# A change to a kernel

A Trainium2 kernel in Tile. Each change is traced through the code before it is run; then its result is given, and at the end why.

## The inputs

From the reference program:

~~~python
D_MODEL = 1024
BATCH = 1
SEQ = 1024
DEPTH = 2
GRID_W = 64
CTX_LEN = 256
N_MIXERS = 2
D_FF = 4 * D_MODEL
CONV_W = 3
ML_HEADS = 8
ML_DV = D_MODEL // ML_HEADS
ML_DQK = ML_DV // 2
ML_QK_COLS = 2 * ML_HEADS * ML_DQK
ML_QKV_COLS = ML_QK_COLS + ML_HEADS * ML_DV
ML_PROJ_COLS = ML_QKV_COLS + ML_HEADS * ML_DV
ML_CHUNK = 128
EPS = 1e-6
N_CONV_LAYERS = (DEPTH + N_MIXERS - 1) // N_MIXERS
N_MLSTM_LAYERS = DEPTH // N_MIXERS
kernel_name = 'hybrid_shortconv_mlstm_dit'
_drawn_inputs = setup_inputs
def setup_inputs(seed: int = 0) -> dict:
    key = jax.random.key(seed)
    ks = jax.random.split(key, 20)
    f32 = jnp.float32
    def nrm(k, shape, fan_in):
        return jax.random.normal(k, shape, f32) * (fan_in ** -0.5)
    x = jax.random.normal(ks[0], (BATCH, SEQ, D_MODEL), f32)
    c = jax.random.normal(ks[1], (BATCH, D_MODEL), f32)
    ctx = jax.random.normal(ks[2], (BATCH, CTX_LEN, D_MODEL), f32)
    c_ctx = jax.random.normal(ks[3], (D_MODEL,), f32)
    norm_w = 1.0 + 0.02 * jax.random.normal(ks[4], (DEPTH, 4, D_MODEL), f32)
    mod_w = nrm(ks[5], (DEPTH, D_MODEL, 6 * D_MODEL), D_MODEL)
    mod_b = 0.01 * jax.random.normal(ks[6], (DEPTH, 6 * D_MODEL), f32)
    mlp_w1 = nrm(ks[7], (DEPTH, D_MODEL, D_FF), D_MODEL)
    mlp_w2 = nrm(ks[8], (DEPTH, D_FF, D_MODEL), D_FF)
    conv_w_in = nrm(ks[9], (N_CONV_LAYERS, D_MODEL, 3 * D_MODEL), D_MODEL)
    conv_w = nrm(ks[10], (N_CONV_LAYERS, CONV_W, D_MODEL), CONV_W)
    conv_w_out = nrm(ks[11], (N_CONV_LAYERS, D_MODEL, D_MODEL), D_MODEL)
    ml_w_qkvo = nrm(ks[12], (N_MLSTM_LAYERS, D_MODEL, ML_PROJ_COLS), D_MODEL)
    ml_w_if = nrm(ks[13], (N_MLSTM_LAYERS, 2, D_MODEL, 2 * ML_HEADS), D_MODEL)
    ig_b = 0.1 * jax.random.normal(ks[14], (N_MLSTM_LAYERS, 2, ML_HEADS), f32)
    fg_b = jnp.linspace(3.0, 6.0, ML_HEADS, dtype=f32) + 0.1 * jax.random.normal(ks[15], (N_MLSTM_LAYERS, 2, ML_HEADS), f32)
    ml_b_if = jnp.concatenate([ig_b, fg_b], axis=-1)
    ml_norm_w = 1.0 + 0.02 * jax.random.normal(ks[16], (N_MLSTM_LAYERS, ML_HEADS * ML_DV), f32)
    ml_w_out = nrm(ks[17], (N_MLSTM_LAYERS, ML_HEADS * ML_DV, D_MODEL), ML_HEADS * ML_DV)
    return {'x': x, 'c': c, 'ctx': ctx, 'c_ctx': c_ctx, 'norm_w': norm_w, 'mod_w': mod_w, 'mod_b': mod_b,
            'mlp_w1': mlp_w1, 'mlp_w2': mlp_w2, 'conv_w_in': conv_w_in, 'conv_w': conv_w,
            'conv_w_out': conv_w_out, 'ml_w_qkvo': ml_w_qkvo, 'ml_w_if': ml_w_if, 'ml_b_if': ml_b_if,
            'ml_norm_w': ml_norm_w, 'ml_w_out': ml_w_out}
def setup_inputs(seed=0):
    import zlib
    import numpy as np
    out = dict(_drawn_inputs(seed))
    spreads = {}
    factors = {}
    for name, (base, spread) in spreads.items():
        noise = np.random.default_rng([zlib.crc32(name.encode()), seed]).standard_normal(out[name].shape)
        drawn = base * np.exp(spread * noise) if base else spread * noise
        out[name] = __import__('jax').numpy.asarray(drawn.astype(out[name].dtype))
    for name, factor in factors.items():
        out[name] = (out[name] * factor).astype(out[name].dtype)
    return out
~~~

## The kernel

This version passes the check below. Parts that the changes do not touch are left out, as marked.

~~~python
from contextlib import ExitStack
import concourse.bass as bass
import concourse.tile as tile
from concourse import mybir
from concourse.masks import make_identity
from concourse._compat import with_exitstack
F32 = mybir.dt.float32
F32R = mybir.dt.float32r
AF = mybir.ActivationFunctionType
ALU = mybir.AluOpType
PSUM = bass.MemoryType.PSUM
P = 128
D = 1024
KD = D // P
CTX = 256
SEQ = 1024
TOK = CTX + SEQ
NT = TOK // P
NCT = CTX // P
DFF = 4096
EPS = 1e-6
HEADS = 8
PASSES = ((0, 0), (0, 1), (1, 0))
C_NORM = 0
C_MODB = 64
C_CONV = 160
C_MLN = 184
C_C = 192
C_GB = 208
N_COLS = 209
# ... lines 31 to 50 left out
):
    nc = tc.nc
    pool = lambda name, **kw: tc.tile_pool(name=name, reuse_waits="tile", **kw)
    cpool = ctx.enter_context(pool("const", bufs=1))
    ident = cpool.tile([P, P], F32, name="ident")
    make_identity(nc, ident)
    cols = cpool.tile([P, N_COLS], F32, name="cols")
    nc.sync.dma_start(cols, cols_in)
    sel = cpool.tile([4, 2], F32, name="sel")
    nc.vector.tensor_add(sel, ident[0:4, 0:4:2], ident[0:4, 1:4:2])
    mhalf = cpool.tile([P, 8], F32, name="mhalf")
    nc.gpsimd.memset(mhalf, -0.5)
    AB = cpool.tile([P, 2, 2, 2, 2, 8], F32, name="AB")
    hold = {}
    def new_hT(es):
        hold["hT"] = es.enter_context(pool("hT", bufs=1, side="right")).tile([P, KD, 2, TOK], F32R, name="hT")
# ... lines 67 to 71 left out
    w_d = tc.dram_tile([2, HEADS, SEQ], F32, name="w_d")
# ... lines 73 to 76 left out
    ringA = ctx.enter_context(pool("ringA", bufs=1))
    small = ctx.enter_context(pool("small", bufs=4))
    acc = ctx.enter_context(pool("acc", bufs=6, space=PSUM))
    tp = ctx.enter_context(pool("tp", bufs=2, space=PSUM))
    NA = 8
    ring = {"n": 0, "slots": []}
    def set_ring(extra=None, n=0, first=0):
        ring["slots"] = [(ringA, i) for i in range(NA)] + [(extra, NA + i) for i in range(n)]
        ring["n"] = first
    def slot(shape):
        pl, i = ring["slots"][ring["n"] % len(ring["slots"])]
        ring["n"] += 1
        return pl.tile(shape, F32R, tag=f"w{i}", name=f"w{i}")
    def split(src, n):
        w = [slot([P, n]) for _ in range(2)]
        nc.scalar.copy(w[0], src)
        nc.vector.tensor_sub(w[1], src, w[0].bitcast(F32))
        return w
    def load_w(src, rp=rawp):
        n = src.shape[-1]
        raw = rp.tile([P, 1024], F32, tag="raw", name="raw")[:, 0:n]
        nc.sync.dma_start(raw, src)
        return split(raw, n)
    def piece(src):
        w = slot([P, 2, 512])
        nc.scalar.copy(w[:, 0], src)
        nc.vector.tensor_sub(w[:, 1], src, w[:, 0].bitcast(F32))
        return w
    def mm_feat(ps, w, t0, n):
        for k in range(KD):
            for i, (a, b) in enumerate(PASSES):
                nc.tensor.matmul(
                    ps,
                    w[a][:, k * P : (k + 1) * P],
                    hold["hT"][:, k, b, t0 : t0 + n],
                    start=(k == 0 and i == 0),
                    stop=(k == KD - 1 and i == 2),
                )
    sig = small.tile([P, 16], F32, tag="sig", name="sig", bufs=1)
    nc.scalar.activation(sig, cols[:, C_C : C_C + 16], AF.Sigmoid)
    sil = cpool.tile([P, 16], F32, name="sil")
    nc.vector.tensor_mul(sil, sig, cols[:, C_C : C_C + 16])
    c4 = cpool.tile([P, KD, 4], F32R, name="c4")
    sil4 = cpool.tile([P, KD, 4], F32, name="sil4")
    nc.gpsimd.memset(sil4, 0.0)
    DIRECT = (0, 1, 2, 3)
# ... lines 123 to 127 left out
    def mod_cols(l, p, src, nv, tp):
# ... lines 129 to 136 left out
        cc = small.tile([P, 2, 8], F32, tag="cc", name="cc", bufs=2)
# ... lines 138 to 141 left out
        g = small.tile([P, 2, 8], F32, tag="cc", name="g", bufs=2)
        nc.vector.tensor_mul(g[:, 0:nv], cc[:, 0:nv], nw)
        pt = tp.tile([P, 512], F32, tag="tp", name="pg")
        nc.tensor.transpose(pt[0 : 8 * nv, 0:P], g[:, 0:nv].rearrange("p v k -> p (v k)"), ident)
        gr = small.tile([16, P], F32, tag="gr", name="gr", bufs=1)
        nc.scalar.copy(gr[0 : 8 * nv], pt[0 : 8 * nv, 0:P])
        nc.sync.dma_start(gate_d[l, n, 0:nv].rearrange("v (k c) -> (v k) c", c=P), gr[0 : 8 * nv])
    def mod_chunk(kk, tp, P0, rps):
        srcs = [mod0[kk, :, h * 1024 : (h + 1) * 1024] for h in range(2)]
        ps = tp.tile([P, 512], F32, tag="tp", name="mod")
        if kk in DIRECT:
            ws = [rps[h].tile([P, 1024], F32, tag="raw", name="raw") for h in range(2)]
# ... lines 154 to 168 left out
        row = P0.tile([4, 256], F32, tag="row", name="row")
# ... lines 170 to 177 left out
        cc = small.tile([P, 2], F32, tag="cc0", name="cc0", bufs=2)
        nc.vector.tensor_add(cc, ps[:, 258:260], mb(1))
        nc.vector.scalar_tensor_tensor(AB[:, 0, 0, 0, :, kk], cc, 1.0, nw, ALU.add, ALU.mult)
    def mod_dve(l, p, tp, MD):
        nv = 2 if l == 0 or p < 2 else 1
        ac = [MD.tile([P, D], F32, tag=f"macc{v}", name="macc") for v in range(nv)]
        for k in range(KD):
            raw = MD.tile([P, D], F32, tag="mraw", name="mraw", bufs=2)
# ... lines 186 to 192 left out
        mc = small.tile([P, 2, 8], F32, tag="mc", name="mc", bufs=2)
        def column(v):
            for h in range(2):
                pt = tp.tile([P, 512], F32, tag="tp", name="pm")
                for k in range(4):
                    kk = 4 * h + k
                    nc.tensor.transpose(pt[:, k * P : (k + 1) * P], ac[v][:, kk * P : (kk + 1) * P], ident)
                nc.vector.reduce_sum(
                    mc[:, v, 4 * h : 4 * h + 4], pt.rearrange("p (k c) -> p k c", c=P), axis=mybir.AxisListType.X
                )
            if v == nv - 1:
                mod_cols(l, p, mc[:, 0:nv], nv, tp)
        return [lambda v=v: column(v) for v in range(nv)]
    def rstd_of(ss, n, scale=1.0 / D):
        r = small.tile([P, 8], F32, tag="rstd", name="rstd", bufs=8)
        nc.gpsimd.tensor_scalar(r[:, 0:n], ss, scale, EPS, ALU.mult, ALU.add)
        nc.gpsimd.tensor_tensor(r[:, 0:n], r[:, 0:n], mhalf[:, 0:n], ALU.pow)
        return r
    def unit(xt, xn, jk):
        ss = small.tile([P, 1], F32, tag="ss", name="ss")
        nc.scalar.activation(jk, xt, AF.Square, accum_out=ss)
        r = rstd_of(ss, 1)
        nc.vector.tensor_scalar(xn, xt, r[:, 0:1], None, ALU.mult)
    def pre_norm(xts, xns, junk, t, l, n, T, tp):
# ... lines 217 to 219 left out
        W = nt * P
# ... lines 221 to 223 left out
        def rest(tp=tp, tag="tp"):
            for k0 in range(0, KD, per):
                pt = tp.tile([P, 512], F32, tag=tag, name="pt")
                val = T.tile([P, per, W], F32, tag="val", name="val")
                for k in range(per):
                    for i, xn in enumerate(xns):
                        o = k * W + i * P
                        nc.tensor.transpose(pt[:, o : o + P], xn[:, (k0 + k) * P : (k0 + k + 1) * P], ident)
                for k in range(per):
                    nc.scalar.activation(
                        val[:, k],
                        pt[:, k * W : (k + 1) * W],
                        AF.Identity,
                        scale=AB[:, l, n, 0, v, k0 + k : k0 + k + 1],
                        bias=AB[:, l, n, 1, v, k0 + k : k0 + k + 1],
                    )
                hh = hold["hT"][:, k0 : k0 + per, :, T0 : T0 + W]
                nc.vector.tensor_copy(hh[:, :, 0], val)
                nc.vector.tensor_sub(hh[:, :, 1], val, hh[:, :, 0].bitcast(F32))
        return rest
    def post_norm(ys, xsrc, G, T, tt):
        xt = T.tile([P, D], F32, tag="xt", name="xt")
        nc.sync.dma_start(xt, xsrc)
        ss = small.tile([P, 2], F32, tag="ss2", name="ss2")
        for h in range(2):
            nc.scalar.activation(tt[:, h * 512 : (h + 1) * 512], ys[h], AF.Square, accum_out=ss[:, h : h + 1])
        s1 = small.tile([P, 1], F32, tag="ss", name="s1")
# ... lines 251 to 257 left out
    class Gates:
        def __init__(self, T, l, n):
            self.T, self.l, self.n, self.v = T, l, n, None
        def __call__(self, t):
            v = 1 if t < NCT else 0
            if v != self.v:
                self.v = v
                self.G = self.T.tile([P, D], F32, tag="G", name="G", bufs=1)
                nc.sync.dma_start(self.G, gate_d[self.l, self.n, v].partition_broadcast(P))
            return self.G
    PIECE = {1: 0, 2: 1, 4: 2, 5: 3, 6: 4, 7: 5, 3: 6}
    def sums(a11, a12, a21, a22, S):
        nc.vector.tensor_add(S[0], a21, a22)
        nc.vector.tensor_sub(S[1], S[0], a11)
        nc.vector.tensor_sub(S[2], a11, a21)
        nc.vector.tensor_sub(S[3], a12, S[1])
    def pre_norm2(xns, t, l, tp):
        v = 1 if t < NCT else 0
        def rest(A, c0, pl, tag, m):
            for k0 in range(0, 4, m):
                val, S = [pl.tile([P, 4, m, P], F32, tag=tag, name=nm) for nm in ("val2", "S2")]
                for kk in range(m):
                    pt = tp.tile([P, 512], F32, tag="tp", name="pt2")
                    for j in range(2):
                        k = k0 + kk + 4 * j
                        for i in range(2):
                            o = (2 * j + i) * P
                            nc.tensor.transpose(pt[:, o : o + P], xns[i][:, k * P : (k + 1) * P], ident)
                    for j in range(2):
                        k = k0 + kk + 4 * j
                        nc.scalar.activation(
                            val[:, 1:3, kk] if j else val[:, 0::3, kk],
                            pt[:, j * 256 : (j + 1) * 256].rearrange("p (i c) -> p i c", c=P),
                            AF.Identity,
                            scale=AB[:, l, 1, 0, v, k : k + 1],
                            bias=AB[:, l, 1, 1, v, k : k + 1],
                        )
                sums(val[:, 0], val[:, 1], val[:, 3], val[:, 2], [S[:, i] for i in range(4)])
                for src, i0, n in ((val, 0, 3), (S, 3, 4)):
                    d = A[:, i0 : i0 + n, :, k0 : k0 + m, c0 : c0 + P]
                    nc.scalar.copy(d[:, :, 0], src[:, 0:n])
                    nc.vector.tensor_sub(d[:, :, 1], src[:, 0:n], d[:, :, 0].bitcast(F32))
        return rest
    def out_proj(l, zsrc, held, wsrc, tiles, xsrc, xdst, T, X, Z, acc, tp, G, A, early):
        ws = [load_w(wsrc[k * P : (k + 1) * P, :]) for k in range(KD)]
        later, xns, left = None, [], []
        for t in tiles:
            zs = Z.tile([P, 2, KD, P], F32R, tag="zs", name="zs")
            last = held(t)
            nz = KD - len(last)
            zt = (Z if l else rawp).tile([P, nz * P if l else 1024], F32, tag="zt" if l else "raw", name="zt")
# ... lines 309 to 314 left out
            ps = [acc.tile([P, 512], F32, tag="acc", name=f"op{h}") for h in range(2)]
# ... lines 316 to 327 left out
            tt = X.tile([P, D], F32, tag="xn", name="tt", bufs=4)
# ... lines 329 to 331 left out
            ss = small.tile([P, 1], F32, tag="ss", name="ss")
# ... lines 333 to 345 left out
    NQ = DFF // P // 2
    def up_weights(l, q, M):
        raw = []
        for j in range(2):
            r = rawp.tile([P, 1024], F32, tag="raw", name="raw")
# ... lines 351 to 353 left out
        t2, t3 = [M.tile([P, 512], F32, tag="tw", name="tw", bufs=2) for _ in range(2)]
# ... lines 355 to 366 left out
    def up_group(l, q, w, A, n, c0, M, acc):
        def prod(ps, i, first):
            for k in range(4):
                for j, (a, b) in enumerate(PASSES):
                    nc.tensor.matmul(
                        ps,
                        w[i][:, a, k * P : (k + 1) * P],
                        A[:, PIECE[i], b, k, :],
                        start=(first and k == 0 and j == 0),
                        stop=(k == 3 and j == 2),
                        skip_group_check=not first,
                    )
        bank = lambda nm: acc.tile([P, 512], F32, tag="acc", name=nm)[:, 0:n]
        st = M.tile([P, 7, n], F32, tag="st7", name="st7")
        r11, r12, r22, c21, u2 = [st[:, i] for i in (0, 1, 2, 5, 6)]
        X, Y, Z, W = bank("psX"), bank("psY"), bank("psZ"), bank("psW")
        add = nc.vector.tensor_add
# ... lines 384 to 406 left out
    def down_sums(l, k, M):
        r = []
        for j in range(2):
            r.append(M.tile([P, 1024], F32, tag=f"rw{j}", name="rw", bufs=1))
            nc.sync.dma_start(r[j], w2[l, (2 * k + j) * P : (2 * k + j + 1) * P, :])
        (b11, b12), (b21, b22) = [(x[:, 0:512], x[:, 512:1024]) for x in r]
        t3 = M.tile([P, 512], F32, tag="tw", name="t3", bufs=2)
# ... lines 414 to 420 left out
        nc.sync.dma_start(t_d[l, k, :, 0:2], r[1].rearrange("p (a b) -> p a b", a=2))
    def mlp_up(l, As, sX, left, acc):
        (A0, n0), (A1, n1) = As
        with pool("M0", bufs=1, side="right") as M:
# ... lines 425 to 438 left out
    def mlp_down(l, pairs, xsrc, finish, T, H, Y, acc, G):
        NP = len(pairs)
        quarter = lambda nm: Y.tile([P, NP, 512], F32, name=nm)
        p1, u2, u4, c22 = quarter("p1"), quarter("u2"), quarter("u4"), quarter("c22")
        def w_piece(i, k):
            row = lambda j: w2[l, (2 * k + j) * P : (2 * k + j + 1) * P, :]
            src = {1: row(0)[:, 0:512], 2: row(1)[:, 0:512], 3: row(1)[:, 512:1024]}
            r = rawp.tile([P, 1024], F32, tag="raw", name="raw2")[:, 0:512]
            nc.sync.dma_start(r, src[i] if i in src else t_d[l, k, :, {4: 0, 6: 1, 5: 2, 7: 3}[i]])
            return piece(r)
        def h_piece(src, shape):
            n = shape[0] * (shape[1] if len(shape) > 1 else 1)
            r = H.tile([P, NP * P], F32, tag="hr", name="hr", bufs=3)[:, 0:n]
            h = H.tile([P, 2, NP * P], F32R, tag="hp", name="hp", bufs=4)[:, :, 0:n]
            dst = r if len(shape) == 1 else r.rearrange("p (k c) -> p k c", c=P)
            nc.sync.dma_start(dst, src)
            nc.scalar.copy(h[:, 0], r)
            nc.vector.tensor_sub(h[:, 1], r, h[:, 0].bitcast(F32))
            return h
        def mm(ps, h, o, w, first, last):
            for j, (a, b) in enumerate(PASSES):
                nc.tensor.matmul(
                    ps, h[:, a, o : o + P], w[:, b], start=(first and j == 0), stop=(last and j == 2)
                )
        add = nc.vector.tensor_add
# ... lines 464 to 481 left out
        def done(t, ys):
            tt = T.tile([P, D], F32, tag="tmp", name="tt")
            xt = post_norm(ys, xsrc(t), G(t), T, tt)
            nxt = finish(t, xt, tt)
            if nxt is not None:
                rests.append(nxt)
        def step():
            if rests:
                rests.pop(0)()
            elif todo:
                todo.pop(0)()
        todo, rests = [], []
        for i in (1, 6, 5, 7, 4, 2, 3):
            ps = [acc.tile([P, 512], F32, tag="acc", name="psd") for _ in pairs]
# ... lines 496 to 521 left out
    def tok(a):
        return lambda t: a[t * P : (t + 1) * P, :]
    def src0(t):
        return cx[t * P : (t + 1) * P, :] if t < NCT else x[(t - NCT) * P : (t - NCT + 1) * P, :]
    GROUPS = ((0, 256), (256, 512), (768, 512))
    all_tiles = list(range(NT))
# ... lines 528 to 530 left out
    T = sT.enter_context(pool("T0", bufs=2, side="right"))
    with ExitStack() as s0:
# ... lines 533 to 535 left out
        zlast = sB.enter_context(pool("zlast", bufs=1)).tile([P, TOK], F32, name="zlast")
        sC = ExitStack()
        C = sC.enter_context(pool("conv", bufs=2))
        def conv_c(psc, n):
            c = C.tile([P, 512], F32, tag="c", name="c")
            nc.scalar.copy(c[:, 0:n], psc[:, 0:n])
            return c
        def conv_y(psu, c, m, t0, n):
            cw = [cols[:, C_CONV + j * 8 + m : C_CONV + j * 8 + m + 1] for j in range(3)]
            u = C.tile([P, 512], F32, tag="u", name="u", bufs=1)
            nc.vector.tensor_mul(u[:, 0:n], psu[:, 0:n], c[:, 0:n])
            y = C.tile([P, 512], F32, tag="y", name="y")
# ... lines 548 to 558 left out
        def conv_z(psb, y, m, t0, n):
            z = zlast[:, t0 : t0 + n] if m == KD - 1 else C.tile([P, 512], F32, tag="z", name="z")[:, 0:n]
            nc.vector.tensor_mul(z, psb[:, 0:n], y[:, 0:n])
            if m < KD - 1:
                nc.sync.dma_start(zd[m, :, t0 : t0 + n], z)
        def conv_mm(w, t0, n, name):
            ps = acc.tile([P, 512], F32, tag="acc", name=name)
            mm_feat(ps[:, 0:n], w, t0, n)
            return ps
        with pool("P0", bufs=2) as P0:
            junk = P0.tile([P, D], mybir.dt.bfloat16, tag="junk", name="junk", bufs=1)
            xt0 = []
            def fetch(tiles):
                for t in tiles:
                    tag, bufs = (("xt", 2), ("xt", 2), ("tmp", 3), ("tmp", 3), ("tmp", 3), ("G", 1))[t % 6]
                    xt = T.tile([P, D], F32, tag=tag, name="xt0", bufs=bufs)
                    nc.sync.dma_start(xt, src0(t))
                    xt0.append(xt)
            def modulated(kk):
                pt = tp.tile([P, 512], F32, tag="tp", name="pt0")
                for t in range(4):
                    nc.tensor.transpose(pt[:, t * P : (t + 1) * P], xt0[t][:, kk * P : (kk + 1) * P], ident)
                val = T.tile([P, 512], F32, tag="val", name="val0")
# ... lines 582 to 593 left out
            ps0 = [[acc.tile([P, 512], F32, tag="acc", name=f"ps0{g}{i}") for i in range(3)] for g in range(2)]
            def conv_k(k):
                for g in range(2):
                    for j in range(3):
                        for i, (a, b) in enumerate(PASSES):
                            nc.tensor.matmul(
                                ps0[g][j][:, 0:256],
                                ws[j][a][:, k * P : (k + 1) * P],
                                hold["hT"][:, k, b, g * 256 : (g + 1) * 256],
                                start=(k == 0 and i == 0),
                                stop=(k == KD - 1 and i == 2),
                            )
# ... lines 606 to 647 left out
            def tick():
                if state["slot"] >= state["due"]:
                    if state["done"]:
                        state["done"].pop(0)()
                    if mods and not state["done"]:
                        state["due"] += 4 if mods[0][0] == 1 and mods[0][1] > 1 else 7
                        state["done"] = mod_dve(*mods.pop(0), tp, MD)
                state["slot"] += 1
# ... lines 656 to 667 left out
        A0 = sA.enter_context(pool("A0", bufs=1, side="right")).tile([P, 7, 2, 4, 384], F32R, name="A0")
        sX, sT = ExitStack(), ExitStack()
        X = sX.enter_context(pool("X", bufs=2, side="right"))
        T = sT.enter_context(pool("T", bufs=3, side="right"))
# ... lines 672 to 680 left out
        with pool("A1", bufs=1) as pA1:
            A1 = pA1.tile([P, 7, 2, 4, 256], F32R, name="A1")
# ... lines 683 to 686 left out
    T = sT.enter_context(pool("T1", bufs=2, side="right"))
    with pool("H", bufs=1) as H, pool("Y", bufs=1, side="right") as Y:
        def finish(t, xt, tt):
            if t >= NCT:
                nc.sync.dma_start(tok(xd[1])(t), xt)
            return pre_norm([xt], [tt], [tt], t, 1, 0, T, tp)
# ... lines 693 to 696 left out
    PG = ((0, 256), (256, 384), (640, 384), (1024, 256))
    R = 40
    HP = 1500
# ... lines 700 to 702 left out
    sgp = sG.enter_context(pool("sg", bufs=2))
    with ExitStack() as s1:
        K1 = s1.enter_context(pool("K1", bufs=1))
        pr = s1.enter_context(pool("pair", bufs=2))
        acol = K1.tile([P, 8, 2, 8], F32, name="acol")
        wkcol = K1.tile([P, NT, 2, 8], F32, name="wkcol")
        flcol = K1.tile([P, 8, 2, 8], F32, name="flcol")
        adb = K1.tile([P, HEADS, NT], F32, name="adb")
        mask = K1.tile([P, 2, P], F32, name="mask")
        lower, upper = slice(0, 64), slice(64, P)
        qz = K1.tile([P, 2, SEQ], F32, name="qz")
# ... lines 714 to 716 left out
        NEG = -1e30
        nc.gpsimd.affine_select(mask[:, 0], mask[:, 0], pattern=[[1, P]], compare_op=ALU.is_ge, fill=NEG, base=0, channel_multiplier=-1)
        nc.gpsimd.affine_select(mask[:, 1], mask[:, 1], pattern=[[-1, P]], compare_op=ALU.is_ge, fill=NEG, base=0, channel_multiplier=1)
        zall = pr.tile([P, TOK], F32, tag="V", name="zall")
        gcol = pr.tile([P, NT, 4, 32], F32, tag="kT", name="gcol")
        nc.gpsimd.memset(gcol, 0.0)
        GP = 288
        def gate_rows():
            for i in range(0, NT, 4):
                n = min(4, NT - i)
                pt = acc.tile([P, 512], F32, tag="acc", name="ptz")
                for t in range(i, i + n):
                    nc.tensor.transpose(
                        pt[:, (t - i) * P : (t - i + 1) * P], gcol[:, t].rearrange("p g c -> p (g c)"), ident
                    )
                nc.scalar.activation(
                    zall[:, i * P : (i + n) * P], pt[:, 0 : n * P], AF.Identity, bias=cols[:, C_GB : C_GB + 1]
                )
        class Pair:
            def __init__(self, j):
                self.j = j
                self.kT = pr.tile([P, TOK], F32, tag="kT", name="kT")
                self.V = pr.tile([P, NT, 2, 129], F32, tag="V", name="V")
                nc.gpsimd.memset(self.V[:, :, :, 128:129], 1.0)
                self.g, self.per = (GP, 3) if j == 0 else (256, 4)
                with tc.high_priority(offset=HP if j == 0 else 0):
                    self.w = load_w(wk[j])
                    n = self.per * self.g
                    src = wvg if j == 0 else wv[j - 1]
                    self.wv = [load_w(src[:, i : min(i + n, KD * self.g)]) for i in range(0, KD * self.g, n)]
            def k(self, groups, ps_pool=tp, tag="tp"):
                for t0, n in groups:
                    ps = ps_pool.tile([P, 512], F32, tag=tag, name="psk")
                    mm_feat(ps[:, 0:n], self.w, t0, n)
                    nc.scalar.copy(self.kT[:, t0 : t0 + n], ps[:, 0:n])
            def v(self, tiles):
                for t in tiles:
                    ps = tp.tile([P, 512], F32, tag="tp", name="psv")
                    for k in range(KD):
                        for i, (a_, b_) in enumerate(PASSES):
                            nc.tensor.matmul(
                                ps[:, 0 : self.g],
                                hold["hT"][:, k, a_, t * P : (t + 1) * P],
                                self.wv[k // self.per][b_][:, k % self.per * self.g : (k % self.per + 1) * self.g],
                                start=(k == 0 and i == 0),
                                stop=(k == KD - 1 and i == 2),
                            )
                    nc.scalar.copy(self.V[:, t, :, 0:128], ps[:, 0:256].rearrange("p (h v) -> p h v", h=2))
                    if self.g > 256:
                        nc.scalar.copy(gcol[:, t, :, 0:8], ps[:, 256:GP].rearrange("p (g c) -> p g c", g=4))
            def q(self, groups):
                w = load_w(wq[self.j])
                for t0, n in groups:
                    ps = tp.tile([P, 512], F32, tag="tp", name="psq")
                    mm_feat(ps[:, 0:n], w, t0, n)
                    for hh, r in enumerate((lower, upper)):
                        nc.scalar.activation(
                            qz[r, hh, t0 - CTX : t0 - CTX + n], ps[r, 0:n], AF.Identity, scale=0.125
                        )
        XG = ((256, 512), (768, 512))
        pair = Pair(0)
        pair.k(PG[0:2], acc, "acc")
        pair.v([0, 1, 2, 3, 4, 5, 7, 9])
        for f in pend:
            f(acc, "acc")
        pair.v([6, 8])
        gate_rows()
        pair.k(PG[2:])
        sT.close()
        with pool("gates", bufs=1, side="right") as gp:
            lf = gp.tile([R, TOK], F32, name="lf")
            nc.sync.dma_start(lf, zall[64 : 64 + R])
            l1 = gp.tile([R, TOK], F32, name="l1")
            nc.scalar.activation(l1, lf, AF.Abs)
# ... lines 791 to 793 left out
            msk = gp.tile([R, TOK], F32, name="msk")
# ... lines 795 to 797 left out
            b = gp.tile([R, TOK], F32, name="b")
            m = gp.tile([R, TOK], F32, name="m")
# ... lines 800 to 810 left out
            a = gp.tile([R, TOK], F32, name="a")
            nc.vector.tensor_sub(a, zall[0:R], b)
            M_ = gp.tile([R, TOK], F32, name="M_")
            nc.vector.tensor_sub(M_, m, b)
            ml = gp.tile([R, NT], F32, name="ml")
            mp = gp.tile([R, NT], F32, name="mp")
            ad = gp.tile([R, NT], F32, name="ad")
            adst = gp.tile([R, NT], F32, name="adst")
# ... lines 819 to 840 left out
            for d, f in ((0, f0), (1, f1)):
                nc.sync.dma_start(ad_d[d], adst[f])
                nc.sync.dma_start(adb[d * 64 : d * 64 + 64], ad_d[d].partition_broadcast(64))
                nc.sync.dma_start(nm_d[d], M_[f, CTX:])
                nc.sync.dma_start(w_d[d], wi[f])
            ring["n"] += 2
            pair.q(XG)
            nxt = Pair(1)
            nxt.k(GROUPS)
            for src, dst, c0 in ((wkr, wkcol, 0), (a, acol, NCT), (m, flcol, NCT)):
                pt = acc.tile([P, 512], F32, tag="acc", name="ptg")
                for c in range(c0, NT):
                    nc.tensor.transpose(
                        pt[:, (c - c0) * R : (c - c0 + 1) * R], src[:, c * P : (c + 1) * P], ident[0:R, 0:R]
                    )
# ... lines 856 to 858 left out
        hp = s1.enter_context(pool("head", bufs=2, side="right"))
        sts = [hp.tile([P, NT, 2, 129], F32, name=f"st{i}", bufs=1) for i in range(2)]
        for t in sts:
            nc.gpsimd.memset(t[upper, :, 0], 0.0)
            nc.gpsimd.memset(t[lower, :, 1], 0.0)
        def states(pair):
            j = pair.j
            for c in range(NT):
                pk = acc.tile([P, 512], F32, tag="acc", name="pk")
                nc.tensor.transpose(pk[:, 0:P], pair.kT[:, c * P : (c + 1) * P], ident)
                kk = hp.tile([P, 2, 2, 64], F32, tag="kk", name="kk")
                for hh in range(2):
                    nc.vector.tensor_mul(
                        kk[:, hh],
                        pk[:, hh * 64 : hh * 64 + 64].unsqueeze(1).broadcast_to([P, 2, 64]),
                        wkcol[:, c, :, 2 * j + hh].unsqueeze(2).broadcast_to([P, 2, 64]),
                    )
                sb = 1 - c if c < NCT else NT + 1 - c
                for hh in range(2):
                    o = 128 + hh * 129
                    nc.tensor.matmul(
                        pk[:, o : o + 129], kk[:, hh].rearrange("p d q -> p (d q)"), pair.V[:, c, hh],
                        start=True, stop=True,
                    )
                    nc.scalar.copy(sts[hh][lower, c, 0], pk[lower, o : o + 129])
                    nc.vector.tensor_copy(sts[hh][upper, sb, 1], pk[upper, o : o + 129])
            for hh in range(2):
                h = 2 * j + hh
                for s_ in range(1, NT - 1):
                    nc.vector.scalar_tensor_tensor(
                        sts[hh][:, s_], sts[hh][:, s_ - 1], adb[:, h, s_ : s_ + 1], sts[hh][:, s_], ALU.mult, ALU.add
                    )
        def attend(pair, hh):
            h = 2 * pair.j + hh
            kT, V, st = pair.kT, pair.V, sts[hh]
            qw = hp.tile([P, SEQ], F32, tag="qw", name="qw")
            for d, r in enumerate((lower, upper)):
                nc.sync.dma_start(qw[r], w_d[d, h].partition_broadcast(64))
                nc.vector.tensor_mul(qw[r], qw[r], qz[hh * 64 : hh * 64 + 64, hh])
            if pair.j < HEADS // 2 - 1:
                hb = hp.tile([P, 8, P], F32, tag="hb", name="hb")
            else:
                hb = pr.tile([P, 8, P], F32, tag="V" if hh else "kT", name="hb")
            ssq = small.tile([P, 8], F32, tag="ssq", name="ssq", bufs=4)
            Dm = {}
            def front(c):
                if c % 2 == 0:
                    D2 = hp.tile([P, 2, 2 * P], F32, tag="Dm", name="Dm")
                    nc.sync.dma_start(D2, nm_d[:, h, c * P : (c + 2) * P].partition_broadcast(P))
                    for d in range(2):
                        nc.vector.tensor_add(
                            ch(D2[:, d]), ch(D2[:, d]), mask[:, d].unsqueeze(1).broadcast_to([P, 2, P])
                        )
                    Dm[c], Dm[c + 1] = D2[:, :, 0:P], D2[:, :, P : 2 * P]
                Dc = Dm[c]
                for d in range(2):
                    nc.scalar.activation(Dc[:, d], Dc[:, d], AF.Exp, bias=acol[:, c, d, h : h + 1])
                po = acc.tile([P, 512], F32, tag="acc", name="po")
                g = c + NCT
                nc.tensor.matmul(
                    po[:, 0:P], kT[:, g * P : (g + 1) * P], qz[:, hh, c * P : (c + 1) * P], start=True, stop=True
                )
                pm = hp.tile([P, 2, P], F32, tag="pm", name="pm")
                nc.vector.tensor_mul(pm, po[:, 0:P].unsqueeze(1).broadcast_to([P, 2, P]), Dc)
                return po, pm
            def back(c, po, pm):
                g = c + NCT
                o = po[:, 128:386].rearrange("p (d v) -> p d v", d=2)
                steps = (g - 1, NT - g)
                for d in range(2):
                    nc.tensor.matmul(o[:, d], pm[:, d], V[:, g, hh], start=True, stop=False)
                    nc.tensor.matmul(
                        o[:, d], qw[:, c * P : (c + 1) * P], st[:, steps[d], d], start=False, stop=True
                    )
                dn = small.tile([P, 2], F32, tag="dn", name="dn")
                nc.scalar.activation(dn, o[:, :, 128], AF.Abs)
                nc.vector.tensor_max(dn, dn, flcol[:, c, :, h])
                nc.vector.reciprocal(dn, dn)
                h1 = hp.tile([P, P], F32, tag="h1", name="h1")
                nc.scalar.activation(h1, o[:, 0, 0:P], AF.Identity, scale=dn[:, 0:1])
                nc.vector.scalar_tensor_tensor(hb[:, c], o[:, 1, 0:P], dn[:, 1:2], h1, ALU.mult, ALU.add)
                nc.scalar.activation(h1, hb[:, c], AF.Square, accum_out=ssq[:, c : c + 1])
            nxt_ = front(0)
            for c in range(8):
                cur = nxt_
                if c < 7:
                    nxt_ = front(c + 1)
                back(c, *cur)
            def out_gate():
                r = rstd_of(ssq, 8, 1.0 / P)
                for i in range(0, 8, 4):
                    nc.vector.tensor_mul(
                        hb[:, i : i + 4], hb[:, i : i + 4], r[:, i : i + 4].unsqueeze(2).broadcast_to([P, 4, P])
                    )
                w = load_w(wo[h])
                sg = sgp.tile([P, SEQ], F32, tag="sg", name="sg")
                for t0, n in XG:
                    ps = tp.tile([P, 512], F32, tag="tp", name="pso")
                    mm_feat(ps, w, t0, n)
                    nc.scalar.activation(sg[:, t0 - CTX : t0 - CTX + n], ps, AF.Sigmoid)
                return sg
            def read_out(sg):
                for i in range(2):
                    pt = acc.tile([P, 512], F32, tag="acc", name="pth")
                    for c in range(4):
                        nc.tensor.transpose(pt[:, c * P : (c + 1) * P], hb[:, 4 * i + c], ident)
                    sl = slice(i * 512, (i + 1) * 512)
                    nc.vector.scalar_tensor_tensor(
                        sg[:, sl], pt, cols[:, C_MLN + h : C_MLN + h + 1], sg[:, sl], ALU.mult, ALU.mult
                    )
                if h < HEADS - 2:
                    nc.sync.dma_start(gd[h], sg)
            return out_gate, read_out
        fin = []
        for j in range(HEADS // 2):
            if j:
                pair = nxt if j == 1 else Pair(j)
                if j > 1:
                    pair.k(GROUPS)
                pair.v(all_tiles)
                pair.q(XG)
            if j < HEADS // 2 - 1:
                for og, ro in fin:
                    ro(og())
                fin = []
            states(pair)
            fin += [attend(pair, hh) for hh in range(2)]
        for og, ro in fin[:2]:
            ro(og())
        fin = fin[2:]
        sgs = [og() for og, _ in fin]
        for (_, ro), sg in zip(fin, sgs):
            ro(sg)
    sH.close()
    sA, sX, sT = ExitStack(), ExitStack(), ExitStack()
    A0 = sA.enter_context(pool("A2", bufs=1, side="right")).tile([P, 7, 2, 4, 256], F32R, name="A2")
    X = sX.enter_context(pool("X2", bufs=2, side="right"))
    T = sT.enter_context(pool("T2", bufs=3, side="right"))
# ... lines 997 to 1006 left out
    with pool("A3", bufs=1) as pA1:
        A1 = pA1.tile([P, 7, 2, 4, 256], F32R, name="A3")
# ... lines 1009 to 1011 left out
        def finish2(t, xt, tt):
            for h in range(2):
                sl = slice(h * 512, (h + 1) * 512)
                nc.sync.dma_start(out[(t - NCT) * P : (t - NCT + 1) * P, sl], xt[:, sl])
# ... lines 1016 to 1061 left out
def kernel(**inputs):
# ... lines 1063 to 1069 left out
    for name, a in lay_out(inputs).items():
        a = _np.ascontiguousarray(a)
        arrays[f"in_{name}_dram"] = a
        args[name] = nc.dram_tensor(f"in_{name}_dram", a.shape, _mybir.dt.from_np(a.dtype), kind="ExternalInput").ap()
    out = nc.dram_tensor("out_0_dram", (SEQ, D), F32, kind="ExternalOutput").ap()
# ... lines 1075 to 1079 left out
~~~

## The check

Each version is built for the chip and then run in the instruction-level simulator with its race detector on. The run must end, and the outputs must be finite and agree with the reference within bounds. A version can fail by a data race, a semaphore race, a deadlock, NaN or inf, wrong values, a read of memory that it has not written, or a refusal by the build. The simulator fills memory that was never written with NaN and refuses most reads of bytes that still belong to an earlier tile. Tile gives a tile its slot at its first write; tiles of one tag take their slots in the order in which the code first writes them, while other ready work may be reordered; a deadlock over slots is found when the kernel is built.

## Change 1, to the kernel above

~~~diff
--- before.py
+++ after.py
@@ -745,12 +745,13 @@
                     src = wvg if j == 0 else wv[j - 1]
                     self.wv = [load_w(src[:, i : min(i + n, KD * self.g)]) for i in range(0, KD * self.g, n)]
             def k(self, groups, ps_pool=tp, tag="tp"):
-                for t0, n in groups:
+                def unit(t0, n):
                     ps = ps_pool.tile([P, 512], F32, tag=tag, name="psk")
                     mm_feat(ps[:, 0:n], self.w, t0, n)
                     nc.scalar.copy(self.kT[:, t0 : t0 + n], ps[:, 0:n])
+                return [lambda g=g: unit(*g) for g in groups]
             def v(self, tiles):
-                for t in tiles:
+                def unit(t):
                     ps = tp.tile([P, 512], F32, tag="tp", name="psv")
                     for k in range(KD):
                         for i, (a_, b_) in enumerate(PASSES):
@@ -764,24 +765,39 @@
                     nc.scalar.copy(self.V[:, t, :, 0:128], ps[:, 0:256].rearrange("p (h v) -> p h v", h=2))
                     if self.g > 256:
                         nc.scalar.copy(gcol[:, t, :, 0:8], ps[:, 256:GP].rearrange("p (g c) -> p g c", g=4))
-            def q(self, groups):
-                w = load_w(wq[self.j])
-                for t0, n in groups:
+                return [lambda t=t: unit(t) for t in tiles]
+            def q(self):
+                w = {}
+                def unit(t0, n):
+                    if not w:
+                        w[0] = load_w(wq[self.j])
                     ps = tp.tile([P, 512], F32, tag="tp", name="psq")
-                    mm_feat(ps[:, 0:n], w, t0, n)
+                    mm_feat(ps[:, 0:n], w[0], t0, n)
                     for hh, r in enumerate((lower, upper)):
                         nc.scalar.activation(
                             qz[r, hh, t0 - CTX : t0 - CTX + n], ps[r, 0:n], AF.Identity, scale=0.125
                         )
+                return [lambda g=g: unit(*g) for g in XG]
+        def run(units):
+            for u in units:
+                u()
+        class Spread:
+            def __init__(self, units, steps):
+                self.units, self.n, self.steps, self.done, self.i = units, len(units), steps, 0, 0
+            def __call__(self):
+                self.i += 1
+                while self.done * self.steps < self.i * self.n and self.done < self.n:
+                    self.units[self.done]()
+                    self.done += 1
         XG = ((256, 512), (768, 512))
         pair = Pair(0)
-        pair.k(PG[0:2], acc, "acc")
-        pair.v([0, 1, 2, 3, 4, 5, 7, 9])
+        run(pair.k(PG[0:2], acc, "acc"))
+        run(pair.v([0, 1, 2, 3, 4, 5, 7, 9]))
         for f in pend:
             f(acc, "acc")
-        pair.v([6, 8])
+        run(pair.v([6, 8]))
         gate_rows()
-        pair.k(PG[2:])
+        run(pair.k(PG[2:]))
         sT.close()
         with pool("gates", bufs=1, side="right") as gp:
             lf = gp.tile([R, TOK], F32, name="lf")
@@ -844,9 +860,9 @@
                 nc.sync.dma_start(nm_d[d], M_[f, CTX:])
                 nc.sync.dma_start(w_d[d], wi[f])
             ring["n"] += 2
-            pair.q(XG)
+            run(pair.q())
             nxt = Pair(1)
-            nxt.k(GROUPS)
+            run(nxt.k(GROUPS))
             for src, dst, c0 in ((wkr, wkcol, 0), (a, acol, NCT), (m, flcol, NCT)):
                 pt = acc.tile([P, 512], F32, tag="acc", name="ptg")
                 for c in range(c0, NT):
@@ -861,7 +877,7 @@
         for t in sts:
             nc.gpsimd.memset(t[upper, :, 0], 0.0)
             nc.gpsimd.memset(t[lower, :, 1], 0.0)
-        def states(pair):
+        def states(pair, step):
             j = pair.j
             for c in range(NT):
                 pk = acc.tile([P, 512], F32, tag="acc", name="pk")
@@ -874,6 +890,7 @@
                         wkcol[:, c, :, 2 * j + hh].unsqueeze(2).broadcast_to([P, 2, 64]),
                     )
                 sb = 1 - c if c < NCT else NT + 1 - c
+                step()
                 for hh in range(2):
                     o = 128 + hh * 129
                     nc.tensor.matmul(
@@ -888,20 +905,21 @@
                     nc.vector.scalar_tensor_tensor(
                         sts[hh][:, s_], sts[hh][:, s_ - 1], adb[:, h, s_ : s_ + 1], sts[hh][:, s_], ALU.mult, ALU.add
                     )
-        def attend(pair, hh):
-            h = 2 * pair.j + hh
-            kT, V, st = pair.kT, pair.V, sts[hh]
-            qw = hp.tile([P, SEQ], F32, tag="qw", name="qw")
-            for d, r in enumerate((lower, upper)):
-                nc.sync.dma_start(qw[r], w_d[d, h].partition_broadcast(64))
-                nc.vector.tensor_mul(qw[r], qw[r], qz[hh * 64 : hh * 64 + 64, hh])
-            if pair.j < HEADS // 2 - 1:
-                hb = hp.tile([P, 8, P], F32, tag="hb", name="hb")
-            else:
-                hb = pr.tile([P, 8, P], F32, tag="V" if hh else "kT", name="hb")
-            ssq = small.tile([P, 8], F32, tag="ssq", name="ssq", bufs=4)
-            Dm = {}
-            def front(c):
+        class Head:
+            def __init__(self, pair, hh):
+                self.pair, self.hh, self.h = pair, hh, 2 * pair.j + hh
+                self.qw = hp.tile([P, SEQ], F32, tag="qw", name="qw")
+                for d, r in enumerate((lower, upper)):
+                    nc.sync.dma_start(self.qw[r], w_d[d, self.h].partition_broadcast(64))
+                    nc.vector.tensor_mul(self.qw[r], self.qw[r], qz[hh * 64 : hh * 64 + 64, hh])
+                if pair.j < HEADS // 2 - 1:
+                    self.hb = hp.tile([P, 8, P], F32, tag="hb", name="hb")
+                else:
+                    self.hb = pr.tile([P, 8, P], F32, tag="V" if hh else "kT", name="hb")
+                self.ssq = small.tile([P, 8], F32, tag="ssq", name="ssq", bufs=4)
+                self.Dm = {}
+            def front(self, c):
+                h = self.h
                 if c % 2 == 0:
                     D2 = hp.tile([P, 2, 2 * P], F32, tag="Dm", name="Dm")
                     nc.sync.dma_start(D2, nm_d[:, h, c * P : (c + 2) * P].partition_broadcast(P))
@@ -909,55 +927,63 @@
                         nc.vector.tensor_add(
                             ch(D2[:, d]), ch(D2[:, d]), mask[:, d].unsqueeze(1).broadcast_to([P, 2, P])
                         )
-                    Dm[c], Dm[c + 1] = D2[:, :, 0:P], D2[:, :, P : 2 * P]
-                Dc = Dm[c]
+                    self.Dm[c], self.Dm[c + 1] = D2[:, :, 0:P], D2[:, :, P : 2 * P]
+                Dc = self.Dm[c]
                 for d in range(2):
                     nc.scalar.activation(Dc[:, d], Dc[:, d], AF.Exp, bias=acol[:, c, d, h : h + 1])
                 po = acc.tile([P, 512], F32, tag="acc", name="po")
                 g = c + NCT
                 nc.tensor.matmul(
-                    po[:, 0:P], kT[:, g * P : (g + 1) * P], qz[:, hh, c * P : (c + 1) * P], start=True, stop=True
+                    po[:, 0:P], self.pair.kT[:, g * P : (g + 1) * P], qz[:, self.hh, c * P : (c + 1) * P],
+                    start=True, stop=True,
                 )
                 pm = hp.tile([P, 2, P], F32, tag="pm", name="pm")
                 nc.vector.tensor_mul(pm, po[:, 0:P].unsqueeze(1).broadcast_to([P, 2, P]), Dc)
                 return po, pm
-            def back(c, po, pm):
+            def back(self, c, po, pm):
                 g = c + NCT
                 o = po[:, 128:386].rearrange("p (d v) -> p d v", d=2)
                 steps = (g - 1, NT - g)
                 for d in range(2):
-                    nc.tensor.matmul(o[:, d], pm[:, d], V[:, g, hh], start=True, stop=False)
+                    nc.tensor.matmul(o[:, d], pm[:, d], self.pair.V[:, g, self.hh], start=True, stop=False)
                     nc.tensor.matmul(
-                        o[:, d], qw[:, c * P : (c + 1) * P], st[:, steps[d], d], start=False, stop=True
+                        o[:, d], self.qw[:, c * P : (c + 1) * P], sts[self.hh][:, steps[d], d], start=False, stop=True
                     )
                 dn = small.tile([P, 2], F32, tag="dn", name="dn")
                 nc.scalar.activation(dn, o[:, :, 128], AF.Abs)
-                nc.vector.tensor_max(dn, dn, flcol[:, c, :, h])
+                nc.vector.tensor_max(dn, dn, flcol[:, c, :, self.h])
                 nc.vector.reciprocal(dn, dn)
                 h1 = hp.tile([P, P], F32, tag="h1", name="h1")
                 nc.scalar.activation(h1, o[:, 0, 0:P], AF.Identity, scale=dn[:, 0:1])
-                nc.vector.scalar_tensor_tensor(hb[:, c], o[:, 1, 0:P], dn[:, 1:2], h1, ALU.mult, ALU.add)
-                nc.scalar.activation(h1, hb[:, c], AF.Square, accum_out=ssq[:, c : c + 1])
-            nxt_ = front(0)
-            for c in range(8):
-                cur = nxt_
-                if c < 7:
-                    nxt_ = front(c + 1)
-                back(c, *cur)
-            def out_gate():
-                r = rstd_of(ssq, 8, 1.0 / P)
+                nc.vector.scalar_tensor_tensor(self.hb[:, c], o[:, 1, 0:P], dn[:, 1:2], h1, ALU.mult, ALU.add)
+                nc.scalar.activation(h1, self.hb[:, c], AF.Square, accum_out=self.ssq[:, c : c + 1])
+            def out_gate(self):
+                def unit(i):
+                    if i == 0:
+                        self.wo = load_w(wo[self.h])
+                        self.sg = sgp.tile([P, SEQ], F32, tag="sg", name="sg")
+                    if i % 2 == 0:
+                        self.po = tp.tile([P, 512], F32, tag="tp", name="pso")
+                    t0 = CTX + i // 2 * 512
+                    for k in range(i % 2 * 4, i % 2 * 4 + 4):
+                        for n, (a, b) in enumerate(PASSES):
+                            nc.tensor.matmul(
+                                self.po,
+                                self.wo[a][:, k * P : (k + 1) * P],
+                                hold["hT"][:, k, b, t0 : t0 + 512],
+                                start=(k == 0 and n == 0),
+                                stop=(k == KD - 1 and n == 2),
+                            )
+                    if i % 2:
+                        nc.scalar.activation(self.sg[:, t0 - CTX : t0 - CTX + 512], self.po, AF.Sigmoid)
+                return [lambda i=i: unit(i) for i in range(4)]
+            def read_out(self):
+                hb, sg, h = self.hb, self.sg, self.h
+                r = rstd_of(self.ssq, 8, 1.0 / P)
                 for i in range(0, 8, 4):
                     nc.vector.tensor_mul(
                         hb[:, i : i + 4], hb[:, i : i + 4], r[:, i : i + 4].unsqueeze(2).broadcast_to([P, 4, P])
                     )
-                w = load_w(wo[h])
-                sg = sgp.tile([P, SEQ], F32, tag="sg", name="sg")
-                for t0, n in XG:
-                    ps = tp.tile([P, 512], F32, tag="tp", name="pso")
-                    mm_feat(ps, w, t0, n)
-                    nc.scalar.activation(sg[:, t0 - CTX : t0 - CTX + n], ps, AF.Sigmoid)
-                return sg
-            def read_out(sg):
                 for i in range(2):
                     pt = acc.tile([P, 512], F32, tag="acc", name="pth")
                     for c in range(4):
@@ -968,27 +994,38 @@
                     )
                 if h < HEADS - 2:
                     nc.sync.dma_start(gd[h], sg)
-            return out_gate, read_out
-        fin = []
-        for j in range(HEADS // 2):
-            if j:
-                pair = nxt if j == 1 else Pair(j)
-                if j > 1:
-                    pair.k(GROUPS)
-                pair.v(all_tiles)
-                pair.q(XG)
-            if j < HEADS // 2 - 1:
-                for og, ro in fin:
-                    ro(og())
-                fin = []
-            states(pair)
-            fin += [attend(pair, hh) for hh in range(2)]
-        for og, ro in fin[:2]:
-            ro(og())
-        fin = fin[2:]
-        sgs = [og() for og, _ in fin]
-        for (_, ro), sg in zip(fin, sgs):
-            ro(sg)
+        def attend(pair, heads, step):
+            items = [(h, c) for h in heads for c in range(8)]
+            nxt_ = heads[0].front(0)
+            for i, (hd, c) in enumerate(items):
+                cur = nxt_
+                if i + 1 < len(items):
+                    nxt_ = items[i + 1][0].front(items[i + 1][1])
+                step()
+                hd.back(c, *cur)
+        NPR = HEADS // 2
+        rest = lambda heads: [u for hd in heads for u in hd.out_gate() + [hd.read_out]]
+        heads, old = [], []
+        for j in range(NPR):
+            if j == 0:
+                between, ahead = nxt.v([0, 1, 2]), nxt.v(all_tiles[3:]) + nxt.q()
+            else:
+                pair, old = nxt, heads
+                if j < NPR - 1:
+                    between = rest(old)
+                    nxt = Pair(j + 1)
+                    ahead = nxt.k(GROUPS) + nxt.v(all_tiles) + nxt.q()
+                else:
+                    between = rest(old[0:1])
+                    ahead = None
+            states(pair, Spread(between, NT))
+            heads = [Head(pair, hh) for hh in range(2)]
+            if ahead is None:
+                ahead = rest(old[1:2]) + heads[0].out_gate() + heads[1].out_gate()
+            attend(pair, heads, Spread(ahead, 16))
+        for hd in heads:
+            hd.read_out()
+        sgs = [hd.sg for hd in heads]
     sH.close()
     sA, sX, sT = ExitStack(), ExitStack(), ExitStack()
     A0 = sA.enter_context(pool("A2", bufs=1, side="right")).tile([P, 7, 2, 4, 256], F32R, name="A2")
~~~

### Trace

1. Hunks in order.
 - `Pair.k`, `Pair.v`, `Pair.q` now return lists of closures. `q` loads `wq` (two ring slots, tags `w{i}`) in its first unit. PSUM tags `tp`/`acc` as before.
 - `run` and `Spread` are new. The calls for pair 0 become `run(...)`.
 - `run(pair.q())`, `run(nxt.k(GROUPS))` after `ring["n"] += 2`.
 - `states` takes `step`, called between the `kk` products and the state matmuls of chunk c.
 - `attend` splits into class `Head` (tags `qw`, `hb`, `ssq`, `Dm`) and a driver over 16 items with `step()` before each `back`.
 - `out_gate` becomes four units: it loads `wo[h]` (two ring slots), takes `sg`, and uses one `tp` tile per two units. `rstd_of` and the `hb` scaling move into `read_out`.
 - The driver creates `Pair(j + 1)` inside iteration j, and interleaves `between` with `states` and `ahead` with `attend`.

2. `Spread` arithmetic. `while self.done * self.steps < self.i * self.n and self.done < self.n`: with n = 9, steps = 16, i = 1 runs unit 0 (0 < 9, then 16 < 9 fails). At i = 15 the bound is 135 and done reaches 9. With n = 10 and steps 10, one unit runs per step. Every list finishes by the last step, so no unit is lost.

3. Does `nxt.q()` overwrite `qz`, which has one buffer, while the current heads still need it? For j = 0, `ahead` has 7 + 2 = 9 units. Unit 7 (columns 0:512) runs when 112 < 9i, so i = 13, item 12 (head 1, c = 4); the front of item 13 is already emitted, and fronts c = 0..3 of head 1 came earlier. Unit 8 (columns 512:1024) needs 128 < 9i, i = 15, item 14; the front of item 15 (c = 7) is emitted just before that `step()`. For j = 1, 2 the count is 3 + 10 + 2 = 15: unit 13 at i = 14, unit 14 at i = 15. Same result. Both `qw` tiles read `qz` in `Head.__init__`, before. `back` reads `qw`, not `qz`. Every read precedes the overwrite in code order, and Tile orders the WAR.

4. Pair buffers. Tag `V` in pool `pair`, two slots: `zall`, V0, V1, V2, V3, then `hb` of the last head 1. `Pair(2)` memsets V2 at the start of j = 1, into V0's slot; V0's last reader is the final `back` of j = 0, already emitted. Tag `kT`: `gcol`, kT0, kT1, kT2, kT3, `hb`; kT2 is written in `ahead` of j = 1, after kT0's last front. The last `hb` tiles replace kT2 and V2, finished in j = 2. These close.

5. Other tags. `hb` has two buffers: the heads of j = 1 are made after `states`, whose `between` has both `read_out` calls of the old heads. For j = 3 the old head 1 keeps its `hb`, while the new ones come from `pr`. `sg` with two buffers in j = 3: old head 0's is read out in `between`, old head 1's `read_out` precedes the new heads' `out_gate` in `ahead`. `ssq` has four buffers, enough for two generations. `self.sg` is written by unit 3 before `read_out` in list order. No cycle here.

6. PSUM. In `states`, `step()` sits between `pk[:, 0:P]` being read and its later columns being written. A unit run there takes `tp`, or one `acc` tile at a time in `read_out`; `pk` holds one of six `acc` banks. The split `out_gate` keeps `self.po` open over two units with `start` at k = 0 and `stop` at k = 7, in a bank of its own; `between` units interleave only with other banks. The Trainium skill's PSUM page ties accumulation trouble to groups sharing a bank, and none shares here.

7. Ring of weights. `slot` takes `ring["slots"][ring["n"] % len(ring["slots"])]`; `NA = 8` slots lie in `ringA`, which has bufs=1. Whether an `extra` pool is attached here is in left-out code. A clue: pair 0 takes 2 for `wk` and, with per = 3 and g = 288 (2304 columns by 864), three loads, 6 slots: exactly 8. Then `ring["n"] += 2` skips two, which in a ring of eight steps over the pair's `w`, still read by `pair.k(PG[2:])`, and lands on `wv` slots freed earlier. In a ring of ten it would skip free slots. Eight fits the code.

8. Slots with eight, relative to pair 0 at 0..7. Skip 0, 1; q of pair 0: 2, 3. `Pair(1)`: `w` 4, 5; `wv` (2048 columns by 1024, two loads) 6, 7, 0, 1. j = 0: `between` and `ahead` use `wv`, then `nxt.q()` loads 2, 3. No trouble so far.

9. j = 1. `between = rest(old)` only builds closures; then `nxt = Pair(j + 1)` emits loads at once: `w` of pair 2 in 4, 5 and `wv` in 6, 7, 0, 1. The previous tenants were all read earlier. Their new readers, `nxt.k(GROUPS)` and `nxt.v(all_tiles)`, are in `ahead`, emitted only in `attend`.

10. `states(pair, Spread(between, NT))` now runs the old heads' units. Head 0, unit 0: `load_w(wo[0])` takes 2, 3; q of pair 1 is done with them. Five units later head 1, unit 0: `load_w(wo[1])` takes 4, 5. These hold `w` of pair 2, written but not yet read by anyone. Demand is 6 + 2 + 2 = 10 slots in eight.

11. Can the scheduler escape by hoisting the pair 2 key matmuls? `wo[1]`'s `nc.scalar.copy(w[0], src)` needs the release of `w` of pair 2, hence all three `k` units. Each `k` unit writes a fresh `psk` with tag `tp`, by default `ps_pool=tp`. Tiles of one tag are first written in code order, and head 1's `pso`, also tag `tp`, comes before `psk`. `pso` is first written by matmuls that read `self.wo[a]`, that is `wo[1]`. So: `wo[1]` waits for `psk` matmuls, `psk` waits behind `pso`, `pso` waits for `wo[1]`. Two `tp` buffers do not help, since the constraint is order. The cycle is closed whatever the priorities.

12. Was this absent before? The old driver ran `pair.k`, `pair.v`, `pair.q` before `ro(og())`, so all six slots were spent before `wo` was asked for. The prefetch across `between` is new.

13. With at least ten slots the cycle vanishes, so the remaining doubt is an unseen `extra`. SBUF speaks against it: `hT` alone is 8 × 2 × 1280 × 4 = 80 KiB, besides the ring's 32 KiB, the pair, head and `sg` pools.

14. Weighing: `qz` reuse, the riskiest-looking overlap, closes by step 3, and the pool tags close by steps 4 and 5. The ring cycle at j = 1 is independent of schedule if the ring has eight slots, and it would be met while the kernel is built. The forecast is a deadlock over the weight slots `w4`, `w5` (by relative count).

Verdict before the run: it deadlocks (chance of passing: 15 in 100).

### Result

The version deadlocked.

~~~text
DeadlockException: Deadlock detected!
Tile w0_13895 (needed by I-13897, InstTensorCopy from kernel.py::92) is waiting for a slot of tag 'w0' (without tag= or offset=, a tile's tag is its name) of pool 'ringA' (bufs=1); all of that tag's slots are held by w0_13740.
Tile w2_14668 (needed by I-14670, InstTensorCopy from kernel.py::92) is waiting for a slot of tag 'w2' (without tag= or offset=, a tile's tag is its name) of pool 'ringA' (bufs=1); all of that tag's slots are held by w2_13746.
Tile raw_14777 (needed by I-14778, InstDMACopy from kernel.py::98) is waiting for a slot of tag 'raw' (without tag= or offset=, a tile's tag is its name) of pool 'raw' (bufs=3); all of that tag's slots are held by raw_13893, raw_14666, raw_14771.
Tile w4_14773 (needed by I-14775, InstTensorCopy from kernel.py::92) is waiting for a slot of tag 'w4' (without tag= or offset=, a tile's tag is its name) of pool 'ringA' (bufs=1); all of that tag's slots are held by w4_13752.
Tile Dm_15229 (needed by I-15230, InstDMACopy from kernel.py::925) is waiting for a slot of tag 'Dm' (without tag= or offset=, a tile's tag is its name) of pool 'head' (bufs=2); all of that tag's slots are held by Dm_15083, Dm_15137.
Tile qw_16004 (needed by I-16005, InstDMACopy from kernel.py::913) is waiting for a slot of tag 'qw' (without tag= or offset=, a tile's tag is its name) of pool 'head' (bufs=2); all of that tag's slots are held by qw_15069, qw_15076.
If the tiles on a line above must be live at the same time, raise bufs= for their tag or give some of them another tag.
  line 1112, in kernel: with _tile.TileContext(nc) as tc:
~~~

## Trying a fix

Steps 9 to 11 found it, with the ring numbered four off. `w0_13895` is `wo[1]`, blocked by `w0_13740`, the `w` of `Pair(2)`; `w2_13746` and `w4_13752` are its `wv`. The repair must run `between` before those six slots are taken.

~~~diff
--- before.py
+++ after.py
@@ -1014,10 +1014,11 @@
                 if j < NPR - 1:
                     between = rest(old)
-                    nxt = Pair(j + 1)
-                    ahead = nxt.k(GROUPS) + nxt.v(all_tiles) + nxt.q()
                 else:
                     between = rest(old[0:1])
-                    ahead = None
+                ahead = None
             states(pair, Spread(between, NT))
+            if 0 < j < NPR - 1:
+                nxt = Pair(j + 1)
+                ahead = nxt.k(GROUPS) + nxt.v(all_tiles) + nxt.q()
             heads = [Head(pair, hh) for hh in range(2)]
             if ahead is None:
~~~

At j = 1, `wo[0]` and `wo[1]` take slots 0 to 3, `Pair(2)` takes 4 to 7, 0 and 1, and its `q` takes 2 and 3. Every former tenant's readers are already emitted; j = 2 and j = 3 follow likewise. No tile or byte is added, and the waits for `Dm` and `qw` look like consequences. A race or wrong value hidden by the deadlock remains the main risk. Chance of passing: 85 in 100.

The patched version passed the check.

The run confirms that taking `Pair(j + 1)` after `states` clears the deadlock and that the check finds no second fault behind it; the patched version was not run on a chip. The try's "must" is too strict: coding the new pair's `k` units before head 1's `wo` load would also break this cycle, and so would the ten slots of step 13 if SBUF had room. The patch cures the fault for the check. It gives up coding the next pair's `w` and `wv` loads ahead of `between`, and keeps `ahead` spread over `attend`. The reading of the `Dm` and `qw` waits as consequences fits, since they went with the cycle.

## Why change 1 failed

The deciding rule is Tile's: a tile takes its slot at its first write, and tiles of one tag are first written in code order, so a reader that writes a later tile of a tag cannot pass the tag's earlier tiles to free the slot it reads from. The ring's eight slots come from `NA = 8`, which the message supports. Before the change, each pair's weights had their readers coded before the next `wo` was loaded.

On a chip. The build stops while the instructions are being ordered, so no program exists and nothing reaches a chip.

The trace in hindsight. Steps 9 to 11 decided it. Two details are wrong, and neither matters to the verdict. Step 4 lists `zall` before V0, but the memset in `Pair(0)` writes V0 before `gate_rows` first writes `zall`; V2 still follows V0's slot. Step 6's last clause is too wide: the two matmuls of each `pk` share its bank, though each group is closed before the next starts. The open doubt of steps 7 and 13, a ring of eight or more, rested on left-out `set_ring` calls. The message supports eight: six slots for pair 2 and two for the first `wo` bring the next load back to `w0`. Step 14's relative `w4`, `w5` are `w0` and, likely, `w1`; the ring starts at another offset. The later waits at `w2` and `w4` fit pair 2's `wq` and then pair 3's `w`. The patched version bears out the conclusions of steps 3 to 5 as far as the check reaches: with the cycle gone, the reuse of `qz` and of the pool tags passed.

To carry over. When a change prefetches tiles into a rotating slot ring but defers their readers, count every slot taken between load and reader, and check whether those readers wait, by a shared tag or by data, behind the work that wants the slot.
